# Transformer layer: two gated feed-forward blocks around a two-branch attention mixer

A Trainium2 kernel in Tile, and a series of changes to it. Each change is traced through the code, then its result is given.

The kernel keeps 256 token rows as two halves of 128 and streams the weights in 256-row pairs through raw slots into a 19-slot ring of high and low float32r parts. Ordinary units multiply with three terms from `xhi`, `xlo`, `whi` and `wlo`. Pairs marked `seven` use seven products in place of eight, with row sums in `ahi`/`alo`, weight differences formed in `p["slot"]`, and four shared PSUM banks that `combine` folds into `tmp`. One loop over `items` emits the tasks that are due, the callbacks and the matmuls, while ScalarE, VectorE and accumulating DMAs do the splitting. `rel` and `due` place each task between the last reader of its buffer and the next user, and the framework adds the semaphores from the order of accesses.

## The inputs

The reference program's inputs, by name, type and shape:

~~~text
x: float32 [1, 256, 2048]
ffn1_pre_g: float32 [1, 2048]
ffn1_w_in: float32 [1, 2048, 11264]
ffn1_w_out: float32 [1, 5632, 2048]
ffn1_post_g: float32 [1, 2048]
mix_pre_g: float32 [1, 2048]
w_in: float32 [1, 2048, 9752]
cmp_pos_k: float32 [1, 32, 128]
cmp_k_w1: float32 [1, 4096, 128]
cmp_k_w2: float32 [1, 128, 128]
cmp_pos_v: float32 [1, 32, 128]
cmp_v_w1: float32 [1, 4096, 128]
cmp_v_w2: float32 [1, 128, 128]
w_branch_sb: float32 [1, 1024, 2048]
w_branch_nsa: float32 [1, 1024, 2048]
w_out: float32 [1, 2048, 2048]
mix_post_g: float32 [1, 2048]
ffn2_pre_g: float32 [1, 2048]
ffn2_w_in: float32 [1, 2048, 11264]
ffn2_w_out: float32 [1, 5632, 2048]
ffn2_post_g: float32 [1, 2048]
~~~

## The kernel

This version passes the check below. Parts that the changes do not touch are left out, as marked.

~~~python
from contextlib import ExitStack
import numpy as np
import concourse.bass as bass
import concourse.tile as tile
from concourse import mybir
from concourse._compat import with_exitstack
F32 = mybir.dt.float32
F32R = mybir.dt.float32r
AF = mybir.ActivationFunctionType
ALU = mybir.AluOpType
AX = mybir.AxisListType
P = 128
T = 256
D = 2048
FF = 5632
NF = FF // 512
KT = D // P
KF = FF // P
HEADS = 8
EPS = 1e-6
SCALE = 128.0**-0.5
N_CMP = 15
LEAD = 5
RING = 19
RAWS = 2
AHEAD = 5
IN_SEVEN = (3, 5)
IN_DMA = (1,)
OUT_DMA = ()
OUT_SEVEN = (2, 5, 8, 11, 14)
SEVENS = 2
TRACE = None
C_ID = 0
C_DIST = 128
C_VALID = 384
C_INV = 512
C_CB = 640
C_ROW = 880
C_HALF = 882
C_ONE = 883
C_N = 884
R_A, R_B, R_C, R_D, R_E = 0, 2048, 4096, 6144, 8192
H_HALF = KF * P
def constants():
# ... lines 45 to 48 left out
    d = P + p - s
    c[:, C_DIST : C_DIST + T] = np.where(d >= 0, d, 1e33)
    past = s[:, :P] < p
    c[:, C_VALID : C_VALID + P] = past
# ... lines 53 to 63 left out
def backwards(ap):
# ... lines 65 to 70 left out
    )
def falling(ap):
    part, (step, n), last = [list(q) for q in ap.ap]
    return bass.AP(tensor=ap.tensor, offset=ap.offset + step * (n - 1), ap=[part, [-step, n], last])
@with_exitstack
def layer(ctx: ExitStack, tc: tile.TileContext, a: dict):
    nc = tc.nc
    ctx.enter_context(tc.manual_schedule())
    pool = ctx.enter_context(tc.tile_pool(name="sb", bufs=1))
    psum = ctx.enter_context(
        tc.tile_pool(name="ps", bufs=1, space=bass.MemoryType.PSUM)
    )
    x = pool.tile([P, 2, D], F32, name="x")
    xhi = pool.tile([P, 2, KT, P], F32R, name="xhi")
    xlo = pool.tile([P, 2, KT, P], F32R, name="xlo")
    big = pool.tile([P, 2 * H_HALF], F32, name="big")
    gbuf = pool.tile([P, D], F32, name="gbuf")
    whi = pool.tile([P, RING * 512], F32R, name="whi")
    wlo = pool.tile([P, RING * 512], F32R, name="wlo")
    ahi = pool.tile([P, SEVENS, 4, P], F32R, name="ahi")
    alo = pool.tile([P, SEVENS, 4, P], F32R, name="alo")
    raw = pool.tile([P, RAWS, 2048], F32, name="raw")
    tmp = pool.tile([P, 2, 1024], F32, name="tmp")
    att = pool.tile([P, 1540], F32, name="att")
    cst = pool.tile([P, C_N], F32, name="cst")
    gpre = pool.tile([P, 3, KT], F32, name="gpre")
    w2 = pool.tile([P, 2, P], F32, name="w2")
    pos = pool.tile([P, 2, 32], F32, name="pos")
    gates = pool.tile([P, 2, 24], F32, name="gates")
    st = pool.tile([P, 96], F32, name="st")
    two_banks = [psum.tile([P, 1024], F32, name=f"bank{i}") for i in range(4)]
    bank = [two_banks[i // 2][:, 512 * (i % 2) : 512 * (i % 2) + 512] for i in range(8)]
    vcr = att[:, 768:1024].rearrange("p (g d) -> p g d", g=2)
    h1v = att[:, 1024:1280].rearrange("p (g i c) -> p g i c", g=2, i=4)
    h1k = att[:, 1280:1310]
    kct = att[:, 1312:1342]
    ident = cst[:, C_ID : C_ID + P]
    neg_half = cst[:, C_HALF : C_HALF + 1]
    def ssq(h):
        return st[:, 4 * h : 4 * h + 4]
    def col(i, h):
        return st[:, 8 + 2 * i + h : 9 + 2 * i + h]
    def rs(h):
        return col(0, h)
    def rsqrt(out, total, ms, k):
        nc.vector.tensor_scalar(ms, total, k / D, k * EPS, ALU.mult, ALU.add)
        nc.gpsimd.tensor_tensor(out, ms, neg_half, ALU.pow)
    def region(off, n):
        return big[:, off : off + n]
    def halves(off):
        return region(off, 2048).rearrange("p (h c) -> p h c", h=2)
    def headsT(off):
        return region(off, 2048).rearrange("p (k t) -> p k t", k=HEADS)
# ... lines 124 to 132 left out
    xt0 = region(0, 4096).rearrange("p (k t) -> p k t", k=KT)
    def hid(h, kt, n=4):
        o = h * H_HALF + kt * P
        return big[:, o : o + n * P]
    def post(h, lo, n):
        o = h * H_HALF + lo
        return big[:, o : o + n]
    steps, pairs, units = [], [], []
    def step(src, first, nk, lhs, dest, done, width=1024, segs=None, bound=False, seven=(), by_dma=(), combine=None, slot7=None):
        st_ = dict(
            lhs=lhs, dest=dest, done=done, segs=segs or [(0, 512), (512, 512)], bound=bound,
            combine=combine, slot7=slot7, seq=[], leaves_x=False, n7=len(seven), ffn=segs is not None and width == 1024,
        )
        steps.append(st_)
        for i in range(nk // 2):
            p = dict(step=st_, i=i, n=len(pairs), src=src[first + i], width=2 * width, seven=i in seven, by_dma=i in by_dma)
            pairs.append(p)
            p["units"] = []
            if p["seven"]:
                p["last7"] = i == max(seven)
                st_["seq"].append(p)
                continue
            for sub in range(2):
                u = dict(step=st_, kt=2 * i + sub, pair=p, sub=sub, off=sub * width, width=width, n=len(units))
                units.append(u)
                p["units"].append(u)
                st_["seq"].append(u)
        st_["first"] = next(q["n"] for q in st_["seq"] if "kt" in q)
        st_["last"] = units[-1]["n"]
        return st_
    def plain(kt, h):
        return kt
# ... lines 165 to 174 left out
        def __init__(self, engine, eng):
            self.engine, self.eng = engine, eng
        def __getattr__(self, name):
            clock[self.eng] = max(clock[self.eng], clock["item"]) + self.usual.get(name, 0.45)
            return getattr(self.engine, name)
    vector, scalar = Metered(nc.vector, "DVE"), Metered(nc.scalar, "ACT")
    def spend(eng, *columns):
        t = max(clock[eng], clock["item"])
        for n in columns:
            t += (n + 151) / 960 if eng == "DVE" else (n + 236) / 1200
        clock[eng] = t
    def task(eng, us, fn, deps=(), rel=-1, due=0):
        t = dict(eng=eng, us=us, fn=fn, deps=[d for d in deps if d], rel=rel, due=due, end=None, seq=count[0])
        count[0] += 1
        tasks[eng].append(t)
        return t
    def after(n, fn):
        due.setdefault(now[0] + n, []).append(fn)
    def at(i, fn):
        due.setdefault(i, []).append(fn)
    def split_group(h, slot, src):
# ... lines 196 to 200 left out
        spend("DVE", 512)
    def split_by_dma(h, slot, src, rel, due, dma=True):
        hi = xhi[:, h, slot : slot + 4, :].rearrange("p k t -> p (k t)")
        lo = xlo[:, h, slot : slot + 4, :].rearrange("p k t -> p (k t)")
        if not dma:
            t = task("ACT", 0.62, lambda: nc.scalar.activation(hi, src, AF.Copy), rel=rel, due=due)
            task("DVE", 0.69, lambda: nc.vector.tensor_sub(lo, src, hi.bitcast(F32)), deps=[t], rel=rel, due=due)
            return
        t = task("ACT", 0.62, lambda: nc.scalar.activation(lo, src, AF.Copy, scale=-1.0), rel=rel, due=due)
        d = task("POOL", 0.86, lambda: nc.gpsimd.dma_start(lo, src, accum_op=ALU.add), deps=[t], rel=rel, due=due)
        d["dma"] = 0.5
        task("ACT", 0.62, lambda: nc.scalar.activation(hi, src, AF.Copy), rel=rel, due=due)
    def transpose4(dst, src):
        for i in range(4):
            nc.tensor.transpose(dst[:, i * P : (i + 1) * P], src[:, i * P : (i + 1) * P], ident)
    def vector_transpose4(delay, dst, src):
        def part(i):
            rows = slice(32 * i, 32 * i + 32)
            v = src[rows].rearrange("p (k q c) -> p k q c", k=4, q=4)
            for q in range(4):
                vector.transpose(dst[32 * q : 32 * q + 32, :, rows], v[:, :, q, :])
# ... lines 222 to 244 left out
    def pre_norm_rs(h, junk):
        nc.scalar.activation(junk, x[:, h, :], AF.Square, accum_out=col(2, h))
        rsqrt(rs(h), col(2, h), col(3, h), 1.0)
    def square(h, j, b, y):
        nc.scalar.activation(
            tmp[:, h, b * 512 : (b + 1) * 512], y, AF.Square,
            accum_out=ssq(h)[:, 2 * j + b : 2 * j + b + 1],
        )
    def gain(h, j, b, y):
        o = j * 1024 + b * 512
        nc.vector.tensor_mul(post(h, o, 512), y, gbuf[:, o : o + 512])
    def post_part(h, banks):
        for b in range(2):
            square(h, 0, b, banks[b])
            gain(h, 0, b, banks[b])
    def post_norm(h, banks, factor, norm, out=None):
        square(h, 1, 0, banks[0])
        gain(h, 1, 0, banks[0])
        square(h, 1, 1, banks[1])
        nc.vector.reduce_sum(col(2, h), ssq(h), axis=AX.X)
        rsqrt(col(1, h), col(2, h), col(3, h), 1.0 / (factor * factor))
        gain(h, 1, 1, banks[1])
        def residual(*gs):
            for g in gs:
                o = g * 512
                nc.vector.scalar_tensor_tensor(
                    x[:, h, o : o + 512], post(h, o, 512), col(1, h), x[:, h, o : o + 512],
                    ALU.mult, ALU.add,
                )
                if out is not None:
                    nc.sync.dma_start(out[h * P : (h + 1) * P, o : o + 512], x[:, h, o : o + 512])
        residual(0, 1)
        if out is not None:
            residual(2, 3)
            return
        after(9, lambda: residual(2, 3))
        for g, n in enumerate(((3, 6, 12, 18), (3, 8, 15, 21))[h]):
            after(n, lambda g=g: pre_norm_group(h, g, norm))
        after(24, lambda: pre_norm_rs(h, post(h, D, D)))
    SWAP = [(512, 512), (0, 512)]
    sums = att[:, 0:512]
    u2 = att[:, 512:1024]
    side = [[None], [None], [None], [None]]
    def side_sums(side, slot, a11, a12, a21, a22, rel, due):
        v = sums.rearrange("p (k t) -> p k t", k=4)
        hi, lo = ahi[:, slot], alo[:, slot]
        def add():
            nc.vector.tensor_add(v[:, 0], a21, a22)
            nc.vector.tensor_sub(v[:, 1], v[:, 0], a11)
            nc.vector.tensor_sub(v[:, 2], a21, a11)
            nc.vector.tensor_sub(v[:, 3], a12, v[:, 1])
        k = dict(rel=rel, due=due)
        t = task("DVE", 1.16, add, deps=[side[0]], **k)
        c = task("ACT", 0.62, lambda: nc.scalar.activation(hi, v, AF.Copy), deps=[t], **k)
        side[0] = task("DVE", 0.69, lambda: nc.vector.tensor_sub(lo, v, hi.bitcast(F32)), deps=[c], **k)
    def combine(p5, p7, p1, p6, p57):
        nc.scalar.copy(tmp[:, 0, 0:512], p1)
        nc.vector.tensor_add(u2, p6, tmp[:, 0, 0:512])
        mid = tmp.rearrange("p h c -> p (h c)")[:, 512:1536].rearrange("p (b c) -> p b c", b=2)
        nc.vector.tensor_add(mid, p57.rearrange("p (b c) -> p b c", b=2), u2.unsqueeze(1).to_broadcast([P, 2, 512]))
        nc.vector.tensor_add(tmp[:, 1, 512:1024], p7, tmp[:, 0, 512:1024])
        spend("ACT", 512)
        clock["DVE"] = max(clock["DVE"], clock["ACT"])
        spend("DVE", 512, 1024, 512)
    def both(banks):
        return two_banks[next(i for i in range(4) if bank[2 * i] is banks[0])]
    def ffn(win, wout, factor, norm_next, flip, out=None):
        ins = []
        for n in range(NF):
            def dest(h, n=n):
                b = 4 * h + 2 * ((n + flip) % 2)
                return bank[b : b + 2]
            seven = IN_SEVEN if n else ()
            def done(h, n=n, dest=dest, seven=seven):
                g, u = dest(h)
                s = tmp[:, h, 0:512]
                d = tmp[:, h, 512:1024]
                if seven:
                    nc.vector.tensor_add(tmp[:, h, :], both(dest(h)), tmp[:, h, :])
                    nc.scalar.activation(s, s, AF.Silu, scale=rs(h))
                    spend("DVE", 1024)
                    spend("ACT", 512)
                    u = d
                else:
                    nc.scalar.activation(s, g, AF.Silu, scale=rs(h))
                    spend("ACT", 512)
                def rest():
                    nc.vector.scalar_tensor_tensor(d, u, rs(h), s, ALU.mult, ALU.mult)
                    spend("DVE", 560)
                    nc.vector.transpose(s, d)
                    spend("DVE", 512)
                    if h == 0:
                        return
                    o = big.rearrange("p (h k t) -> p h k t", h=2, k=KF)[:, :, 4 * n : 4 * n + 4, :]
                    for i in range(4):
                        rows = slice(32 * i, 32 * i + 32)
                        v = tmp[rows, :, 0:512].rearrange("p h (k q c) -> p h k q c", k=4, q=4)
                        def part(rows=rows, v=v):
                            for q in range(4):
                                nc.scalar.copy(o[32 * q : 32 * q + 32, :, :, rows], v[:, :, :, q, :])
                        task("ACT", 1.65, part, rel=now[0] - 1, due=now[0] + 16)
                after(1, rest)
            s = step(
                win, 8 * n, KT, plain, dest, done, bound=flip and n == 0, segs=SWAP,
                seven=seven, by_dma=IN_DMA if n > 1 else (), combine=combine,
                slot7=lambda i: IN_SEVEN.index(i),
            )
            s["j"] = None
            ins.append(s)
        def add_shared(h, dest):
            y = both(dest(h))
            nc.vector.tensor_add(y, y, tmp[:, h, :])
            spend("DVE", 1024)
        outs = []
        for j in range(2):
            def lhs(kt, h, j=j):
                return 4 * ((j * NF + kt // 4) % 4) + kt % 4
            def dest(h, j=j):
                b = 4 * h + 2 * ((1 - j + flip) % 2)
                return bank[b : b + 2]
            def done(h, j=j, dest=dest):
                if j == 0 or h == 0:
                    add_shared(h, dest)
                if j == 0:
                    after(6, lambda: post_part(h, dest(h)))
                else:
                    post_norm(h, dest(h), factor, norm_next, out)
            slot7 = lambda i, j=j: (j * len(OUT_SEVEN) + OUT_SEVEN.index(i)) % SEVENS
            s = step(wout, 22 * j, KF, lhs, dest, done, segs=SWAP, seven=OUT_SEVEN, by_dma=OUT_DMA, combine=combine, slot7=slot7)
            s["j"] = j
            s["leaves_x"] = j == 1
            if j == 1:
                early_adds.append((s, lambda dest=dest: add_shared(1, dest)))
            outs.append(s)
        ffns.append((ins, outs))
    statics, ffns, early_adds = [], [], []
    flags = set()
    fill = []
    F = [bank[0], bank[1], bank[4], bank[5]]
    def wait(flag):
        while flag not in flags:
            yield
    def sb_attention():
        be, om = att[:, 0:384], att[:, 384:768]
        sc, pt = att[:, 768:1154], att[:, 1156:1540]
# ... lines 390 to 392 left out
        def diag(t):
            return t.rearrange("p (b s) -> p b s", b=3)[:, 0:3:2, :]
        def two(t):
            return t.unsqueeze(1).to_broadcast([P, 2, P])
        vector.memset(sc, 1.0)
        def scores(k):
            z = F[0]
            nc.tensor.matmul(z[:, 0:128], q_sb[:, k, 0:128], k_sb[:, k, 0:128], start=True, stop=True)
            nc.tensor.matmul(z[:, 128:384], q_sb[:, k, 128:256], k_sb[:, k, 0:256], start=True, stop=True)
            scalar.activation(om, z[:, 0:384], AF.Sigmoid, scale=-SCALE)
            scalar.activation(be, z[:, 0:384], AF.Sigmoid, scale=SCALE)
            vector.tensor_tensor(diag(om), diag(om), two(inv), ALU.max)
            for lo, n, o in ((0, 128, 0), (128, 256, 129)):
# ... lines 406 to 412 left out
        def turn(k):
            for i in range(3):
                nc.tensor.transpose(F[1][:, i * P : (i + 1) * P], be[:, i * P : (i + 1) * P], ident)
            scalar.copy(pt, F[1][:, 0:384])
        def values(k):
            o = F[2]
            c = slice(k * P, (k + 1) * P)
            nc.tensor.matmul(o[:, 0:256], v_sb[:, 0, c], pt[:, 0:256], start=True, stop=False)
            nc.tensor.matmul(o[:, 128:256], v_sb[:, 1, c], pt[:, 256:384], start=False, stop=True)
            scalar.copy(q_sb[:, k, :], o[:, 0:256])
# ... lines 423 to 437 left out
        def load(n):
            nc.gpsimd.dma_start(bufs[n % 2], a["w1"][order[n]])
# ... lines 440 to 560 left out
        def weigh(k):
            vector.reciprocal(sm, sm)
            vector.tensor_mul(sm2, sm2, gv[:, :, 1:3, k])
            for i, (o, n) in enumerate(parts):
                vector.tensor_scalar_mul(s[:, o : o + n], s[:, o : o + n], sm[:, i : i + 1])
# ... lines 566 to 576 left out
        def values(k):
            g, i = k // 4, k % 4
            o = F[1]
            c = slice(g * P, (g + 1) * P)
            nc.tensor.matmul(
                o[:, 256:512], vcr[32 * i : 32 * i + 32, g, :], ptc[32 * i : 32 * i + 32, g, :],
                start=True, stop=False,
            )
            for b, vv in enumerate((vs, vw)):
                q = b * 384
                nc.tensor.matmul(o[:, 256:512], vv[:, 0, c], att[:, q : q + 256], start=False, stop=False)
                nc.tensor.matmul(
                    o[:, 384:512], vv[:, 1, c], att[:, q + 256 : q + 384], start=False, stop=b == 1
                )
            scalar.copy(q_nsa[:, k, :], o[:, 256:512])
# ... lines 592 to 607 left out
    def merge_gate(dst):
        scalar.activation(dst, dst, AF.Sigmoid)
# ... lines 610 to 623 left out
    def proj(h, b=2):
        return bank[4 * h + b : 4 * h + b + 2]
    def early(h):
        return proj(h, 0)
    def scaled(dst, src, h, on_act):
        if on_act:
            scalar.activation(dst, src, AF.Copy, scale=rs(h))
        else:
            vector.tensor_scalar_mul(dst, src, rs(h))
    def evac_heads(dst, scale, proj=proj):
        def done(h):
            for b in range(2):
                scaled(tmp[:, h, b * 512 : (b + 1) * 512], proj(h)[b], h, b == 0)
            def turn(r):
                transpose4(F[3], tmp[:, h, r * 512 : (r + 1) * 512])
                o = dst[:, 4 * r : 4 * r + 4, h * P : (h + 1) * P]
                scalar.activation(o, F[3].rearrange("p (k t) -> p k t", k=4), AF.Copy, scale=scale)
            for r in range(2):
                if scale is None:
                    o = dst[:, 4 * r : 4 * r + 4, h * P : (h + 1) * P]
                    vector_transpose4(12 + 4 * r, o, tmp[:, h, r * 512 : (r + 1) * 512])
                else:
                    after(4 + 2 * r, lambda r=r: turn(r))
        return done
    def evac_v(h):
        for b in range(2):
            scaled(v_sb[:, h, b * 512 : (b + 1) * 512], early(h)[b], h, b == 0)
        if h == 1:
            flags.add("v_sb")
# ... lines 653 to 695 left out
        def done(h):
            assert needs in flags
            for b in range(2):
                o = dst[:, h, b * 512 : (b + 1) * 512]
                if "nsa done" in flags:
                    scalar.activation(o, proj(h)[b], AF.Sigmoid, scale=rs(h))
                else:
                    scaled(o, proj(h)[b], h, b == 0)
            if "nsa done" not in flags:
                pending.append(dst[:, h, :])
        return done
    def turns(j):
        return lambda h: bank[4 * h + 2 * j : 4 * h + 2 * j + 2]
    def evac_sb(j):
        def done(h):
            assert "gates done" in flags
            for b in range(2):
                o = m0[j][:, h, b * 512 : (b + 1) * 512]
                vector.tensor_mul(o, turns(j)(h)[b], o)
        return done
    def evac_nsa(j):
        def done(h):
            for b in range(2):
                o = m1[j][:, h, b * 512 : (b + 1) * 512]
                vector.tensor_mul(o, turns(j)(h)[b], o)
            for b in range(2):
                o = m1[j][:, h, b * 512 : (b + 1) * 512]
                m = m0[j][:, h, b * 512 : (b + 1) * 512]
                vector.tensor_add(m, m, o)
            def turn(r):
                b = turns(j)(h)[r]
                transpose4(b, m0[j][:, h, r * 512 : (r + 1) * 512])
                split_group(h, 8 * j + 4 * r, b)
            after(3, lambda: turn(0))
            after(4, lambda: turn(1))
            if j == 1 and h == 1:
                after(5, lambda: load_post(a["mix_post_g"]))
        return done
    def load_post(src):
        nc.gpsimd.dma_start(gbuf, src.to_broadcast([P, D]))
    def mixer():
        wm = a["wm"]
        c = [0]
        def chunk(done, bound=False, proj=proj):
            step(wm, 8 * c[0], KT, plain, proj, done, bound=bound)
            c[0] += 1
# ... lines 742 to 763 left out
        for j in range(2):
            dest = turns(j)
            def done(h, j=j, dest=dest):
                if j == 0:
                    after(6, lambda: post_part(h, dest(h)))
                else:
                    post_norm(h, dest(h), 1.0, 2)
                    if h == 1:
                        after(2, lambda: load_post(a["ffn2_post_g"]))
# ... lines 773 to 786 left out
    tail_from = steps[-1]["first"]
    def put(kind, sub, q):
        where.setdefault((kind, sub, q["n"]), len(items))
        g = q if kind == "s" else q
        use[id(q)] = len(items)
        q.setdefault("start", len(items))
        items.append((kind, sub, q))
    def second():
        nonlocal nb
        put("u", 1, units[nb])
        nb += 1
    for s in steps:
        for q in s["seq"]:
            if "kt" in q:
                lead = LEAD
                if s["ffn"] and not s["bound"]:
                    lead = 1 if s["j"] != 1 else max(1, min(LEAD, 2 + (q["kt"] - KF + 8) // 2))
                na = q["n"]
                while na - nb >= (1 if na < 48 else lead) or (na in bounds and nb < na):
                    second()
                put("u", 0, q)
            else:
                while nb < s["first"]:
                    second()
                for part in range(3):
                    put("s", part, q)
    while nb < len(units):
        second()
    def is_unit(i, sub, s):
        return items[i][0] == "u" and items[i][1] == sub and items[i][2]["step"] is s
    resumed = {}
    for s, fn in early_adds:
        i = [
            i for i in range(1, len(items) - 1)
            if is_unit(i - 1, 1, s) and is_unit(i, 0, s) and is_unit(i + 1, 0, s) and items[i][2]["kt"] >= KF - 8
        ][-2]
        at(i, fn)
        resumed[id(s)] = i
    groups = []
    for s in steps:
        for q in s["seq"]:
            if "kt" not in q:
                groups.append(dict(q=q, sizes=(3, 2, 2), users=[q]))
            elif s["ffn"] and not s["bound"] and q["n"] >= KT and (s["j"] != 1 or q["kt"] < KF - 8):
                if q["sub"] == 0:
                    groups.append(dict(q=q["pair"], sizes=(4,), users=q["pair"]["units"]))
            else:
                groups.append(dict(q=q, sizes=(2,), users=[q]))
    owner = [-1] * RING
    pos_ = 0
    closing = {where["u", 0, s["last"]] for s in steps}
    last = 0
    for g in groups:
        free = -1
        g["at"] = []
        for k, n in enumerate(g["sizes"]):
            if pos_ + n > RING:
                pos_ = 0
            g["at"].append(pos_)
            for r in range(pos_, pos_ + n):
                free = max(free, owner[r])
                if len(g["sizes"]) == 3:
                    owner[r] = where["s", k, g["q"]["n"]]
                else:
                    owner[r] = max(use[id(q)] for q in g["users"])
            pos_ = (pos_ + n) % RING
            g["rel", k] = free
# ... lines 854 to 895 left out
    def took(n, share):
        clock["DMA"] = max(clock["SP"], clock["DMA"]) + 2.85 * share
        landed[n] = clock["DMA"] + 2.0
        clock["SP"] += 0.05
    def finish_pair(n, t):
        spare.append(pairs[n]["place"])
        clock["SP"] = max(clock["SP"], t)
        load_pairs(now[0])
    def lend(h, src, a_, b_):
        windows[2 + h].append((a_, b_))
        def load():
            assert 2 + h in spare, (a_, b_)
            nc.sync.dma_start(x[:, h, :], src)
            clock["DMA"] = max(clock["SP"], clock["DMA"]) + 2.85
        at(a_, load)
    def kept(h):
        return a["out"][h * P : (h + 1) * P, :]
    def spill(h):
        nc.sync.dma_start(kept(h), x[:, h, :])
        clock["DMA"] = max(clock["SP"], clock["DMA"]) + 2.85
    big_ends = [s for s in steps if s["leaves_x"]]
    for h in range(2):
        lend(h, a["x"][h * P : (h + 1) * P, :], 10 + 6 * h, 20 + 6 * h)
        for n, s in enumerate(big_ends):
            w = where["u", h, s["last"]]
            last_ = n == len(big_ends) - 1
            lend(h, a["x"][h * P : (h + 1) * P, :] if n == 0 else kept(h), w - 14, len(items) if last_ else w + 25)
            if not last_:
                at(w + 25, lambda h=h: spill(h))
    def cast(hi, src):
        nc.scalar.activation(hi, src, AF.Copy)
    def low(lo, src, hi):
        nc.vector.tensor_sub(lo, src, hi.bitcast(F32))
    def ring(at_, n):
        c = slice(512 * at_, 512 * (at_ + n))
        return whi[:, c], wlo[:, c]
    A1, A2, A3, A4 = (x_ / 1000 for x_ in (625, 1050, 1480, 1900))
    V1, V2, V3, V4 = (x_ / 1000 for x_ in (690, 1225, 1755, 2290))
    def make_tasks(g):
        q = g["q"]
        p = q["pair"] if "kt" in q else q
        n = p["n"]
        k = dict(rel=g["rel"], due=g["start"])
        mine = p.setdefault("tasks", [])
        need = g["need"] = {}
        if "kt" in q:
            if "first" in g:
                k = dict(rel=g["first"] - 1, due=g["first"])
            u, w = q["n"], q["width"]
            off = q["off"]
# ... lines 946 to 948 left out
            for o in range(0, w, 512 if u == 0 else w):
                cc = slice(o, o + (512 if u == 0 else w))
                def src(o=o):
                    return p["slot"][:, off + o : off + o + (512 if u == 0 else w)]
                def fn(cc=cc, hi=hi, src=src, o=o):
                    if u < KT and o == 0:
                        first_split(u)
                    cast(hi[:, cc], src())
# ... lines 957 to 961 left out
        elif not q["seven"]:
            hi, lo = ring(q["at"][0], 4)
            if q["by_dma"]:
                ds = []
                for o in (0, 1024):
                    c = slice(o, o + 1024)
                    t = task("ACT", A2, lambda c=c: nc.scalar.activation(lo[:, c], p["slot"][:, c], AF.Copy, scale=-1.0), **k)
                    t["pair"] = n
                    d = task("POOL", 0.86, lambda c=c: nc.gpsimd.dma_start(lo[:, c], p["src"][:, c], accum_op=ALU.add), deps=[t], **k)
                    d["dma"] = 1.0
                    ds.append(d)
                    mine.append(t)
                t = task("ACT", A4, lambda: cast(hi, p["slot"]), **k)
                t["pair"] = n
                mine.append(t)
                need[0] = [t] + ds
            else:
                t = task("ACT", A4, lambda: cast(hi, p["slot"]), **k)
                t["pair"] = n
                need[0] = task("DVE", V4, lambda: low(lo, p["slot"], hi), deps=[t], **k)
                mine.append(need[0])
            last_ = True
        else:
            def sub(o, x_, y):
                b = [p["slot"][:, 512 * i : 512 * i + 512] for i in (o, x_, y)]
                nc.vector.tensor_sub(*b)
            hi, lo = ring(q["at"][0], 3)
            hia, loa = ring(q["at"][1], 2)
            hib, lob = ring(q["at"][2], 2)
            h1, h2 = slice(0, 1024), slice(1024, 2048)
            k0, k1, k2 = (dict(rel=g["rel", i], due=g["start"] + i) for i in range(3))
            c3 = task("ACT", A3, lambda: cast(hi, p["slot"][:, 512:2048]), **k0)
            c3["pair"] = n
            l3 = task("DVE", V3, lambda: low(lo, p["slot"][:, 512:2048], hi), deps=[c3], **k0)
            def first_two():
                v = p["slot"][:, 0:1536].rearrange("p (b c) -> p b c", b=3)
                nc.vector.tensor_sub(falling(v[:, 0:2, :]), v[:, 0:1, :].to_broadcast([P, 2, 512]), v[:, 1:3, :])
            t3 = task("DVE", V2, first_two, deps=[l3], due=k1["due"])
            t2 = task("DVE", V1, lambda: sub(2, 2, 1), deps=[t3], due=k2["due"])
            t4 = task("DVE", V1, lambda: sub(3, 3, 2), deps=[t2], due=k2["due"])
            ca = task("ACT", A2, lambda: cast(hia, p["slot"][:, h1]), deps=[t3], **k1)
            la = task("DVE", V2, lambda: low(loa, p["slot"][:, h1], hia), deps=[ca], **k1)
            cb = task("ACT", A2, lambda: cast(hib, p["slot"][:, h2]), deps=[t4], **k2)
            lb = task("DVE", V2, lambda: low(lob, p["slot"][:, h2], hib), deps=[cb], **k2)
            mine += [la, lb]
            need.update({0: l3, 1: la, 2: lb})
            last_ = True
        if last_:
            p["release"] = list(mine)
    def emit(t):
        for d in t["deps"]:
            assert d["end"] is not None
        start = max([clock[t["eng"]]] + [d["end"] for d in t["deps"]])
        if t["rel"] >= 0:
            start = max(start, ends[t["rel"]])
        if "pair" in t:
            start = max(start, landed[t["pair"]])
        t["fn"]()
        clock[t["eng"]] = t["end"] = start + t["us"]
        if "dma" in t:
# ... lines 1022 to 1024 left out
        for p in t.get("of", ()):
            if all(x_["end"] is not None for x_ in p["release"]):
                finish_pair(p["n"], max(x_["end"] for x_ in p["release"]))
    def startable(t, i):
# ... lines 1029 to 1051 left out
    def force(i, ts):
        for t in ts:
            if t["end"] is None:
                force(i, t["deps"])
                if "pair" in t:
                    assert t["pair"] in landed, (t["pair"], i)
                assert t["rel"] < i, (t["rel"], i)
                emit(t)
    def block(q, h):
        return q["step"]["dest"](h)
    def matmuls(kind, sub, q):
        s = q["step"]
        if kind == "u":
            slot = s["lhs"](q["kt"], sub)
            left = (xhi[:, sub, slot, :], xlo[:, sub, slot, :])
            terms = [(i, b) for i in range(3) for b in range(2)]
            if q["n"] == s["last"]:
                terms.sort(key=lambda t: t[1])
            out = []
            for i, b in terms:
                o, n = s["segs"][b]
                out.append((s["dest"](sub)[b], n, left[i == 2], wlo if i == 1 else whi, 512 * q["ring"] + o))
            return out
        c11, c12 = s["dest"](0)
        c21, c22 = s["dest"](1)
        k0 = 2 * q["i"]
        x11, x12 = ((xhi[:, 0, t, :], xlo[:, 0, t, :]) for t in (s["lhs"](k0, 0), s["lhs"](k0 + 1, 0)))
        t = s["lhs"](k0 + 1, 1)
        x22 = xhi[:, 1, t, :], xlo[:, 1, t, :]
        n7 = s["slot7"](q["i"])
        s1, s2, s3, s4 = ((ahi[:, n7, t, :], alo[:, n7, t, :]) for t in range(4))
        rb, ra, rt = q["at"]
        p5, p7, p1, p6 = shared(s)[:4]
        todo = (
            ((p1, x11, rb), (c11, x12, rb + 2), (c12, s4, rb + 1)),
            ((p5, s1, ra + 1), (p7, s3, ra)),
            ((p6, s2, rt), (c21, x22, rt + 1)),
        )[sub]
        return [
            (b, 512, left[i == 2], wlo if i == 1 else whi, 512 * r)
            for i in range(3) for b, left, r in todo
        ]
    def shared(s):
        mine = [b.name if hasattr(b, "name") else id(b) for h in range(2) for b in s["dest"](h)]
        idx = [k for k in range(8) if not any(bank[k] is c for h in range(2) for c in s["dest"](h))]
        assert len(idx) == 4
        return [bank[k] for k in idx] + [both([bank[idx[0]]])]
    program = [matmuls(*i) for i in items]
    for s in steps:
        if s["leaves_x"]:
            i = where["u", 1, s["last"]]
            assert is_unit(i - 1, 1, s)
            b0, b1 = (sorted(program[k], key=lambda m: m[0] is s["dest"](1)[1]) for k in (i - 1, i))
            program[i - 1], program[i] = b0[:3] + b1[:3], b0[3:] + b1[3:]
    seen, final = {}, {}
    for i, (kind, sub, q) in enumerate(items):
        for k, m in enumerate(program[i]):
            key = (id(q["step"]), id(m[0]))
            seen.setdefault(key, (i, k))
            final[key] = (i, k)
    firsts, lasts = set(seen.values()), set(final.values())
    for s in steps:
        if id(s) in resumed:
            for b in s["dest"](1):
                lasts.add(max((i, k) for i in range(resumed[id(s)]) for k, m in enumerate(program[i]) if m[0] is b and items[i][2]["step"] is s))
    def products(i):
        for k, (b, n, left, w, o) in enumerate(program[i]):
            nc.tensor.matmul(b[:, 0:n], left, w[:, o : o + n], start=(i, k) in firsts, stop=(i, k) in lasts, skip_group_check=id(items[i][2]["step"]) in resumed)
            if fill:
                fill.pop(0)()
    def first_sums(n, i):
        f = att[:, 1024:1536].rearrange("p (k t) -> p k t", k=2)
        k = dict(rel=2 * i + 8, due=30 + 4 * n)
        def gained():
            for j in range(2):
                kt = 2 * i + j
                nc.scalar.activation(f[:, j], xt0[:, kt, :], AF.Copy, scale=gpre[:, 0, kt : kt + 1])
        t = task("ACT", 0.9, gained, deps=[side[0][0]], **k)
        side[0][0] = t
        side_sums(side[0], n, f[:, 0, 0:P], f[:, 1, 0:P], f[:, 0, P:T], f[:, 1, P:T], k["rel"], k["due"])
    for n, i in enumerate(IN_SEVEN):
        first_sums(n, i)
    warm = st[:, 95:96]
    nc.vector.memset(warm, 0.0)
    nc.scalar.dma_start(gpre[:, 0, :], a["ffn1_pre_g"])
    nc.scalar.dma_start(xt0[:, 0, :], a["xt"][:, 0, :])
    nc.scalar.activation(st[:, 0:1], warm, AF.Copy)
    for i in range(RAWS + 1):
        pairs[i].update(place=i, slot=places[i])
        for k in (2 * i, 2 * i + 1):
            if k:
                nc.sync.dma_start(xt0[:, k, :], a["xt"][:, k, :])
            n = 512 if k == 0 else 1024
            for o in range(1024 * (k % 2), 1024 * (k % 2) + 1024, n):
                nc.sync.dma_start(places[i][:, o : o + n], pairs[i]["src"][:, o : o + n])
        took(i, 1.5)
    for i in range(RAWS + 1, 8):
        at(2 * i - 5, lambda i=i: nc.sync.dma_start(xt0[:, 2 * i : 2 * i + 2, :], a["xt"][:, 2 * i : 2 * i + 2, :]))
    def late_loads():
        nc.sync.dma_start(cst, a["consts"])
        nc.sync.dma_start(gpre[:, 1, :], a["mix_pre_g"])
        nc.sync.dma_start(gpre[:, 2, :], a["ffn2_pre_g"])
        nc.sync.dma_start(w2, a["w2"])
        nc.sync.dma_start(pos, a["pos"])
    at(20, late_loads)
    def first_split(kt):
        gc = gpre[:, 0, kt : kt + 1]
        nc.scalar.activation(xhi[:, :, kt, :], xt0[:, kt, :].rearrange("p (h t) -> p h t", h=2), AF.Copy, scale=gc)
        nc.vector.scalar_tensor_tensor(
            xlo[:, :, kt, :], xt0[:, kt, :].rearrange("p (h t) -> p h t", h=2), gc,
            xhi[:, :, kt, :].bitcast(F32), ALU.mult, ALU.subtract,
        )
    for h in range(2):
        at(20 + 6 * h, lambda h=h: pre_norm_rs(h, region(4096 + 2048 * h, 2048)))
    at(64, lambda: load_post(a["ffn1_post_g"]))
    for g in groups:
        make_tasks(g)
    def last_use(s, kts, h):
        w = [where["u", h, q["n"]] for q in s["seq"] if "kt" in q and q["kt"] in kts]
        return max(w + [where["s", 2, q["n"]] for q in s["seq"] if "kt" not in q and 2 * q["i"] in kts])
    def first_use(s, kts, h):
        w = [where["u", h, q["n"]] for q in s["seq"] if "kt" in q and q["kt"] in kts]
        return min(w + [where["s", 0, q["n"]] for q in s["seq"] if "kt" not in q and 2 * q["i"] in kts])
    for nf, (ins, outs) in enumerate(ffns):
        turned = [where["u", 1, s["last"]] + 18 for s in ins]
        for G in range(2 * NF):
            s, g = outs[G // NF], G % NF
            kts = range(4 * g, 4 * g + 4)
            for h in range(2):
                if G < 4:
                    rel = last_use(ins[-1], range(4 * G, 4 * G + 4), h)
                else:
                    g4 = (G - 4) % NF
                    rel = last_use(outs[(G - 4) // NF], range(4 * g4, 4 * g4 + 4), h)
                use_ = first_use(s, kts, h)
                split_by_dma(h, 4 * (G % 4), hid(h, 4 * g), max(rel, turned[g]), max(use_ - 6, rel + 1, turned[g] + 1), G > 3 or h == 0)
        held = {}
        for i in IN_SEVEN:
            held[IN_SEVEN.index(i)] = last_use(ins[-1], [2 * i], 0)
        for s in outs:
            for i in OUT_SEVEN:
                slot = s["slot7"](i)
                rel = max(held[slot], turned[i // 2])
                use_ = first_use(s, [2 * i], 0)
                hk = [hid(h, 2 * i + k, 1) for h in range(2) for k in range(2)]
                side_sums(side[2 + nf], slot, *hk, rel, max(use_ - 4, rel + 1))
                held[slot] = last_use(s, [2 * i], 0)
    for p in pairs:
        for t in p["release"]:
            t.setdefault("of", []).append(p)
    need = {}
    for g in groups:
        q = g["q"]
        if "kt" not in q and q["seven"]:
            for part, t in g["need"].items():
                need.setdefault(where["s", part, q["n"]], []).append(t)
        else:
            ts = g["need"][0]
            for t in ts if isinstance(ts, list) else [ts]:
                need.setdefault(g["start"], []).append(t)
    worker = attention()
    for i, (kind, sub, q) in enumerate(items):
        now[0] = i
        clock["item"] = clock["PE"]
        force(i, sorted((t for ts in tasks.values() for t in ts if t["due"] <= i), key=lambda t: t["seq"]))
        for fn in due.pop(i, ()):
            fn()
        advance(i, clock["PE"])
        force(i, need.get(i, ()))
# ... lines 1221 to 1234 left out
_IN_COLS = (0, 1024, 2048, 3072, 4096, 5656, 6680, 7704, 8728)
def kernel(**inputs):
# ... lines 1237 to 1239 left out
    def blocks(w, n):
        k, c = w.shape
        c //= n
        v = w.reshape(k // 256, 2, P, n, c).transpose(3, 0, 2, 1, 4)
        return np.ascontiguousarray(v).reshape(n * k // 256, P, 2 * c)
    def swap(v):
        return v.reshape(-1, P, 2, 2, 512)[:, :, :, ::-1].reshape(-1, P, 2048)
    def ffn_in(w):
        v = w.reshape(8, 2, P, 2, NF, 512)[:, :, :, ::-1].transpose(4, 0, 2, 1, 3, 5)
        return np.ascontiguousarray(v).reshape(8 * NF, P, 2048)
    def column(v):
        return np.ascontiguousarray(v.reshape(KT, P).T)
    def mlp(w):
        v = w.reshape(2, 16, P, P).transpose(0, 2, 1, 3)
        return v.reshape(2, P, 2048)
# ... lines 1255 to 1282 left out
    aps = {
        k[3:-5]: nc.dram_tensor(k, v.shape, mybir.dt.from_np(v.dtype), kind="ExternalInput").ap()
        for k, v in arrays.items()
    }
    aps["out"] = nc.dram_tensor("out_0_dram", (T, D), F32, kind="ExternalOutput").ap()
# ... lines 1288 to 1292 left out
~~~

## The check

Each version is built for the chip and then run in the instruction-level simulator with its race detector on. The run must end, and the outputs must be finite and agree with the reference within bounds. A version can fail by a data race (a PSUM bank conflict among them), a semaphore race, a deadlock, NaN or inf, wrong values, a read of memory that it has not written, or a refusal by the build. The simulator fills memory that was never written with NaN and refuses most reads of bytes that still belong to an earlier tile. Tile gives a tile its slot at its first write; tiles of one tag take their slots in the order in which the code first writes them, while other ready work may be reordered; a deadlock over slots is found when the kernel is built.

## Change 1, to the kernel above

~~~diff
--- before.py
+++ after.py
@@ -351,10 +351,6 @@
             )
             s["j"] = None
             ins.append(s)
-        def add_shared(h, dest):
-            y = both(dest(h))
-            nc.vector.tensor_add(y, y, tmp[:, h, :])
-            spend("DVE", 1024)
         outs = []
         for j in range(2):
             def lhs(kt, h, j=j):
@@ -363,8 +359,8 @@
                 b = 4 * h + 2 * ((1 - j + flip) % 2)
                 return bank[b : b + 2]
             def done(h, j=j, dest=dest):
-                if j == 0 or h == 0:
-                    add_shared(h, dest)
+                y = both(dest(h))
+                nc.vector.tensor_add(y, y, tmp[:, h, :])
                 if j == 0:
                     after(6, lambda: post_part(h, dest(h)))
                 else:
@@ -373,11 +369,9 @@
             s = step(wout, 22 * j, KF, lhs, dest, done, segs=SWAP, seven=OUT_SEVEN, by_dma=OUT_DMA, combine=combine, slot7=slot7)
             s["j"] = j
             s["leaves_x"] = j == 1
-            if j == 1:
-                early_adds.append((s, lambda dest=dest: add_shared(1, dest)))
             outs.append(s)
         ffns.append((ins, outs))
-    statics, ffns, early_adds = [], [], []
+    statics, ffns = [], []
     flags = set()
     fill = []
     F = [bank[0], bank[1], bank[4], bank[5]]
@@ -812,16 +806,6 @@
                     put("s", part, q)
     while nb < len(units):
         second()
-    def is_unit(i, sub, s):
-        return items[i][0] == "u" and items[i][1] == sub and items[i][2]["step"] is s
-    resumed = {}
-    for s, fn in early_adds:
-        i = [
-            i for i in range(1, len(items) - 1)
-            if is_unit(i - 1, 1, s) and is_unit(i, 0, s) and is_unit(i + 1, 0, s) and items[i][2]["kt"] >= KF - 8
-        ][-2]
-        at(i, fn)
-        resumed[id(s)] = i
     groups = []
     for s in steps:
         for q in s["seq"]:
@@ -995,7 +979,7 @@
             l3 = task("DVE", V3, lambda: low(lo, p["slot"][:, 512:2048], hi), deps=[c3], **k0)
             def first_two():
                 v = p["slot"][:, 0:1536].rearrange("p (b c) -> p b c", b=3)
-                nc.vector.tensor_sub(falling(v[:, 0:2, :]), v[:, 0:1, :].to_broadcast([P, 2, 512]), v[:, 1:3, :])
+                nc.vector.tensor_sub(falling(v[:, 0:2, :]), v[:, 0:3:2, :], falling(v[:, 0:2, :]))
             t3 = task("DVE", V2, first_two, deps=[l3], due=k1["due"])
             t2 = task("DVE", V1, lambda: sub(2, 2, 1), deps=[t3], due=k2["due"])
             t4 = task("DVE", V1, lambda: sub(3, 3, 2), deps=[t2], due=k2["due"])
@@ -1097,12 +1081,6 @@
         assert len(idx) == 4
         return [bank[k] for k in idx] + [both([bank[idx[0]]])]
     program = [matmuls(*i) for i in items]
-    for s in steps:
-        if s["leaves_x"]:
-            i = where["u", 1, s["last"]]
-            assert is_unit(i - 1, 1, s)
-            b0, b1 = (sorted(program[k], key=lambda m: m[0] is s["dest"](1)[1]) for k in (i - 1, i))
-            program[i - 1], program[i] = b0[:3] + b1[:3], b0[3:] + b1[3:]
     seen, final = {}, {}
     for i, (kind, sub, q) in enumerate(items):
         for k, m in enumerate(program[i]):
@@ -1110,13 +1088,9 @@
             seen.setdefault(key, (i, k))
             final[key] = (i, k)
     firsts, lasts = set(seen.values()), set(final.values())
-    for s in steps:
-        if id(s) in resumed:
-            for b in s["dest"](1):
-                lasts.add(max((i, k) for i in range(resumed[id(s)]) for k, m in enumerate(program[i]) if m[0] is b and items[i][2]["step"] is s))
     def products(i):
         for k, (b, n, left, w, o) in enumerate(program[i]):
-            nc.tensor.matmul(b[:, 0:n], left, w[:, o : o + n], start=(i, k) in firsts, stop=(i, k) in lasts, skip_group_check=id(items[i][2]["step"]) in resumed)
+            nc.tensor.matmul(b[:, 0:n], left, w[:, o : o + n], start=(i, k) in firsts, stop=(i, k) in lasts)
             if fill:
                 fill.pop(0)()
     def first_sums(n, i):
~~~

The change moves the `add_shared` addition into `done` for every half, drops the early add and the closing matmul reorder, and rewrites the operands of `first_two`. Two things are to be checked: whether `tmp[:, h, :]` still holds the result of `combine` when `done` adds it, and whether `first_two` leaves in `p["slot"]` the differences, sign included, that the later subtractions and products expect.

`combine` fills all four quarters of `tmp`. In an output step the later printed writer is `square`, which `post_part` reaches six items after `done` and `post_norm` reaches after the add. It addresses only `tmp[:, h, ...]`, so closing half 0 leaves `tmp[:, 1, :]` alone. The sums are still there when `done` adds them.

In `first_two`, `falling(v[:, 0:2, :])` visits block 1 and then block 0. The new first operand `v[:, 0:3:2, :]` visits blocks 0 and 2, and the second operand visits blocks 1 and 0. Block 1 receives v0 − v1, but block 0 receives v2 − v0.

Block 0 is ring position `ra`, which `p7` multiplies by s3. `side_sums` builds s3 with `nc.vector.tensor_sub(v[:, 2], a21, a11)`. With the column halves reversed, the blocks are B12, B11, B22, B21, and c21 needs (A21 − A11)(B12 − B22) inside u2 + p7. The kernel now computes the negative. `combine` puts p7 into both quarters of `tmp[:, 1]`, so both outputs of rows 128 to 255 are off by 2·p7 for every seven-product pair.

Verdict: it gives wrong values.

Result: the version gave wrong values.

~~~text
output 0 (1, 256, 2048): relative error 9.835e-01 (under 2e-2 is asked for); farthest at (0, 202, 177): 79.59275817871094 for -71.5404281616211
~~~

## Change 2, to the kernel above

~~~diff
--- before.py
+++ after.py
@@ -351,10 +351,6 @@
             )
             s["j"] = None
             ins.append(s)
-        def add_shared(h, dest):
-            y = both(dest(h))
-            nc.vector.tensor_add(y, y, tmp[:, h, :])
-            spend("DVE", 1024)
         outs = []
         for j in range(2):
             def lhs(kt, h, j=j):
@@ -363,8 +359,8 @@
                 b = 4 * h + 2 * ((1 - j + flip) % 2)
                 return bank[b : b + 2]
             def done(h, j=j, dest=dest):
-                if j == 0 or h == 0:
-                    add_shared(h, dest)
+                y = both(dest(h))
+                nc.vector.tensor_add(y, y, tmp[:, h, :])
                 if j == 0:
                     after(6, lambda: post_part(h, dest(h)))
                 else:
@@ -373,11 +369,9 @@
             s = step(wout, 22 * j, KF, lhs, dest, done, segs=SWAP, seven=OUT_SEVEN, by_dma=OUT_DMA, combine=combine, slot7=slot7)
             s["j"] = j
             s["leaves_x"] = j == 1
-            if j == 1:
-                early_adds.append((s, lambda dest=dest: add_shared(1, dest)))
             outs.append(s)
         ffns.append((ins, outs))
-    statics, ffns, early_adds = [], [], []
+    statics, ffns = [], []
     flags = set()
     fill = []
     F = [bank[0], bank[1], bank[4], bank[5]]
@@ -812,16 +806,6 @@
                     put("s", part, q)
     while nb < len(units):
         second()
-    def is_unit(i, sub, s):
-        return items[i][0] == "u" and items[i][1] == sub and items[i][2]["step"] is s
-    resumed = {}
-    for s, fn in early_adds:
-        i = [
-            i for i in range(1, len(items) - 1)
-            if is_unit(i - 1, 1, s) and is_unit(i, 0, s) and is_unit(i + 1, 0, s) and items[i][2]["kt"] >= KF - 8
-        ][-2]
-        at(i, fn)
-        resumed[id(s)] = i
     groups = []
     for s in steps:
         for q in s["seq"]:
@@ -1097,12 +1081,6 @@
         assert len(idx) == 4
         return [bank[k] for k in idx] + [both([bank[idx[0]]])]
     program = [matmuls(*i) for i in items]
-    for s in steps:
-        if s["leaves_x"]:
-            i = where["u", 1, s["last"]]
-            assert is_unit(i - 1, 1, s)
-            b0, b1 = (sorted(program[k], key=lambda m: m[0] is s["dest"](1)[1]) for k in (i - 1, i))
-            program[i - 1], program[i] = b0[:3] + b1[:3], b0[3:] + b1[3:]
     seen, final = {}, {}
     for i, (kind, sub, q) in enumerate(items):
         for k, m in enumerate(program[i]):
@@ -1110,13 +1088,9 @@
             seen.setdefault(key, (i, k))
             final[key] = (i, k)
     firsts, lasts = set(seen.values()), set(final.values())
-    for s in steps:
-        if id(s) in resumed:
-            for b in s["dest"](1):
-                lasts.add(max((i, k) for i in range(resumed[id(s)]) for k, m in enumerate(program[i]) if m[0] is b and items[i][2]["step"] is s))
     def products(i):
         for k, (b, n, left, w, o) in enumerate(program[i]):
-            nc.tensor.matmul(b[:, 0:n], left, w[:, o : o + n], start=(i, k) in firsts, stop=(i, k) in lasts, skip_group_check=id(items[i][2]["step"]) in resumed)
+            nc.tensor.matmul(b[:, 0:n], left, w[:, o : o + n], start=(i, k) in firsts, stop=(i, k) in lasts)
             if fill:
                 fill.pop(0)()
     def first_sums(n, i):
~~~

The change removes the early add and the closing matmul reorder, so that `done` adds `tmp` to the destination banks for every half of both output steps. Two things are to be checked: whether `tmp[:, h, :]` keeps the result of `combine` until `done` reads it, and whether `firsts` and `lasts` open and close each destination bank's accumulation exactly once before that add.

`combine` leaves p1, p1+p6+p5, p1+p6+p7 and p1+p6+p7+p5 in the four quarters of `tmp`. The last seven-product pair of an output step is 14, and pairs 15 to 21 are ordinary units whose matmuls write only PSUM. The printed writer of `tmp` that comes next is `square`, reached from `post_part` six items after `done`, or from `post_norm` once the add has been issued. It touches only its own `tmp[:, h, ...]`, so `done(0)` cannot disturb `tmp[:, 1, :]`. Both halves read what `combine` wrote.

`seen.setdefault(key, (i, k))` and `final[key] = (i, k)` use the step and the bank object as the key, and `dest` slices one persistent `bank` list. Each bank therefore gets one start and one stop per step. Pairs 0 and 21 are not in `OUT_SEVEN`, so a destination opens on row tile 0 and closes on row tile 43 of its half, with the shared banks under keys of their own. The Trainium skill's PSUM page says a start clears the whole bank's written bits; with a single start, no partial sum is lost before the add.

Verdict: it passes the check.

Result: the version passed the check.

## Change 3, to the kernel above

~~~diff
--- before.py
+++ after.py
@@ -1121,26 +1121,20 @@
                 fill.pop(0)()
     def first_sums(n, i):
         f = att[:, 1024:1536].rearrange("p (k t) -> p k t", k=2)
-        k = dict(rel=2 * i + 8, due=30 + 4 * n)
-        def gained():
-            for j in range(2):
-                kt = 2 * i + j
-                nc.scalar.activation(f[:, j], xt0[:, kt, :], AF.Copy, scale=gpre[:, 0, kt : kt + 1])
-        t = task("ACT", 0.9, gained, deps=[side[0][0]], **k)
-        side[0][0] = t
-        side_sums(side[0], n, f[:, 0, 0:P], f[:, 1, 0:P], f[:, 0, P:T], f[:, 1, P:T], k["rel"], k["due"])
+        for k in range(2):
+            kt = 2 * i + k
+            nc.scalar.activation(f[:, k], xt0[:, kt, :], AF.Copy, scale=gpre[:, 0, kt : kt + 1])
+        side_sums(side[0], n, f[:, 0, 0:P], f[:, 1, 0:P], f[:, 0, P:T], f[:, 1, P:T], now[0] - 1, now[0] + 3)
     for n, i in enumerate(IN_SEVEN):
-        first_sums(n, i)
+        at(24 + 5 * n, lambda n=n, i=i: first_sums(n, i))
     warm = st[:, 95:96]
     nc.vector.memset(warm, 0.0)
-    nc.scalar.dma_start(gpre[:, 0, :], a["ffn1_pre_g"])
-    nc.scalar.dma_start(xt0[:, 0, :], a["xt"][:, 0, :])
+    nc.gpsimd.dma_start(gpre[:, 0, :], a["ffn1_pre_g"])
     nc.scalar.activation(st[:, 0:1], warm, AF.Copy)
     for i in range(RAWS + 1):
         pairs[i].update(place=i, slot=places[i])
         for k in (2 * i, 2 * i + 1):
-            if k:
-                nc.sync.dma_start(xt0[:, k, :], a["xt"][:, k, :])
+            nc.sync.dma_start(xt0[:, k, :], a["xt"][:, k, :])
             n = 512 if k == 0 else 1024
             for o in range(1024 * (k % 2), 1024 * (k % 2) + 1024, n):
                 nc.sync.dma_start(places[i][:, o : o + n], pairs[i]["src"][:, o : o + n])
@@ -1184,7 +1178,7 @@
                     g4 = (G - 4) % NF
                     rel = last_use(outs[(G - 4) // NF], range(4 * g4, 4 * g4 + 4), h)
                 use_ = first_use(s, kts, h)
-                split_by_dma(h, 4 * (G % 4), hid(h, 4 * g), max(rel, turned[g]), max(use_ - 6, rel + 1, turned[g] + 1), G > 3 or h == 0)
+                split_by_dma(h, 4 * (G % 4), hid(h, 4 * g), max(rel, turned[g]), max(use_ - 6, rel + 1, turned[g] + 1))
         held = {}
         for i in IN_SEVEN:
             held[IN_SEVEN.index(i)] = last_use(ins[-1], [2 * i], 0)
~~~

The change schedules `first_sums` at items 24 and 29, moves the first `gpre` and `xt0` loads to other queues, and sends every `split_by_dma` call through the accumulating DMA. Two things are to be checked: whether the first `side_sums` has read `f` before the second `first_sums` overwrites it, and whether each `xlo` slot receives its negated copy and accumulation, in that order, before its matmuls.

At item 24 two activations fill `f` from `xt0` tiles 6 and 7, loaded by the callback of item 1. At item 29 they refill it from tiles 10 and 11, loaded at item 5. The first `side_sums` gets `rel` 23 and `due` 27. The loop forces every task with `t["due"] <= i`, so the `add` that reads `f` is issued by item 27, two items ahead of the refill, and the write-after-read dependency holds ScalarE back. The second sums are due at 32, and pair 3 of the next step first reads a slot at item 43. Without `if k:`, the sync queue loads tile 0.

Dropping the last argument leaves `dma=True`, which alters half 1 for `G` 0 to 3. ScalarE writes `lo` with `scale=-1.0`, and the accumulating DMA has `deps=[t]`, which `force` emits first. The Trainium skill's DMA page ties accumulate and cast to the GpSimd queue, and this is `nc.gpsimd.dma_start`. For these groups `rel + 1` and `turned[g] + 1` lie before `use_ - 6`, so both writes are issued at least six items ahead of the matmuls, which wait on them.

Verdict: it passes the check.

Result: the version passed the check.
